# A change to a kernel

A Trainium2 kernel in raw Bass. Each change is traced through the code before it is run; then its result is given, and at the end why.

## The inputs

From the reference program:

~~~python
D_MODEL = 1024
BATCH = 1
SEQ = 256
DEPTH = 2
GRID_W = 64
CTX_LEN = 256
N_MIXERS = 3
HEAD_DIM = 64
ROPE_BASE = 10000.0
ROPE_PAIRS_PER_AXIS = HEAD_DIM // 4
Q_BLOCK = 128
NORM_EPS = 1e-6
NEG_INF = -1e30
DIFF_HEADS = D_MODEL // (2 * HEAD_DIM)
NA_HEADS = D_MODEL // HEAD_DIM
NA_KH_MAX = 8
NA_KW = 16
SWA_HEADS = D_MODEL // HEAD_DIM
SWA_KV_HEADS = SWA_HEADS // 4
SWA_WINDOW = 128
D_FF = 2816
CONV_W = 3
N_LAYERS_A = (DEPTH + N_MIXERS - 1) // N_MIXERS
N_LAYERS_B = (DEPTH + N_MIXERS - 2) // N_MIXERS
N_LAYERS_C = (DEPTH + N_MIXERS - 3) // N_MIXERS
N_BRANCH = 4
BRANCH_WIDTH = D_MODEL // N_BRANCH
NSA_HEADS = BRANCH_WIDTH // HEAD_DIM
NSA_CMP_LEN = 32
NSA_CMP_STRIDE = 16
NSA_CMP_HIDDEN = 2 * HEAD_DIM
NSA_SEL_LEN = 64
NSA_N_SEL = 16
NSA_WINDOW = 512
NSA_FORCE_BONUS = 1.0e4
POOL_WINDOWS = (2, 4, 8, 16)
POOL_GROUP = BRANCH_WIDTH // len(POOL_WINDOWS)
CONV_WIDTH = 3
FOX_HEADS = BRANCH_WIDTH // HEAD_DIM
ROPE_THETA = 500000.0
ROPE_DIM = HEAD_DIM // 4
def setup_inputs(seed=0):
    out = dict(first_inputs(seed))
    for name, value in second_inputs(seed + 1).items():
        if name != "x":
            out[name + "_2"] = value
    return out
def setup_inputs(seed=0):
    import zlib
    import numpy as np
    out = dict(_drawn_inputs(seed))
    spreads = {}
    factors = {'cmp_pos_2': 4.752, 'cmp_b1_2': 23.454, 'cmp_b2_2': 8.0}
    for name, (base, spread) in spreads.items():
        noise = np.random.default_rng([zlib.crc32(name.encode()), seed]).standard_normal(out[name].shape)
        drawn = base * np.exp(spread * noise) if base else spread * noise
        out[name] = __import__('jax').numpy.asarray(drawn.astype(out[name].dtype))
    for name, factor in factors.items():
        out[name] = (out[name] * factor).astype(out[name].dtype)
    return out
~~~

## The kernel

This version passes the check below. Parts that the changes do not touch are left out, as marked.

~~~python
from contextlib import ExitStack
import concourse.bass as bass
import numpy as np
from concourse import mybir
F32 = mybir.dt.float32
F32R = mybir.dt.float32r
U32 = mybir.dt.uint32
ALU = mybir.AluOpType
ACT = mybir.ActivationFunctionType
AX = mybir.AxisListType.X
P = 128
D = 1024
DT = 8
FF = 2816
FT = 22
HALF_FT = 11
# ... lines 17 to 53 left out
SM, NSM = small_plan()
# ... lines 55 to 89 left out
    for names, ps in ((("c2", "s2"), t.astype(f)), (("cmpc", "cmps"), (np.arange(16) * 16 + 31).astype(f))):
# ... lines 91 to 117 left out
    def add(key, pool_every=1, run=True):
# ... lines 119 to 161 left out
        for key, ks in at.items():
# ... lines 163 to 207 left out
        return 8, 144
    return 8, 256
def unit_products(key):
    kind, l = key[0], key[1]
    if kind == "br":
# ... lines 213 to 218 stand in the diff
SHAPE = [unit_shape(k) for k in KEYS]
GEMM_BEFORE = {}
gemm_count = 0
for key_ in RUNS:
    GEMM_BEFORE[key_] = gemm_count
    gemm_count += unit_products(key_)
def product(key, j=0):
    return GEMM_BEFORE[key] + j + 1
def product_end(v):
    return GEMM_BEFORE[KEYS[v]] + unit_products(KEYS[v])
SPLIT_UNITS = [v for v, k_ in enumerate(KEYS) if k_[0] != "ada"]
SPLIT_AT = {v: u for u, v in enumerate(SPLIT_UNITS)}
def lo_plan():
# ... lines 232 to 234 left out
    for v in range(NU):
        if v not in SPLIT_AT:
            value.append(None)
            continue
# ... lines 239 to 247 left out
    ends = (0, (nk + 1) // 2 * n, nk * n)
    return ends[h], ends[h + 1]
NORM_T = {0: 512, 1: 512, 2: 512, 3: 256, 5: 256, 6: 256, 7: 256}
NORM_AT = {n: a for a, n in enumerate(NORM_T)}
PRESUM = {n: 0 if n in (0, 5) else 6 for n in NORM_T}
# ... lines 253 to 264 stand in the diff
def sums_before(n):
    return sum(SUMS[a] for a in NORM_T if a < n)
def presums_before(n):
    return sum(max(PRESUM[a] - 1, 0) for a in NORM_T if a < n)
def split_base(n):
    return DT * sum(SPLIT_HALVES[:SPLIT_NORMS.index(n)])
def bass_two_block_decoder(nc, wstream, first, small, consts, late, rpb, xin, out):
    ctx = ExitStack()
    with ctx:
# ... lines 274 to 277 left out
        SMALL = sb("SMALL", [P, NSM])
        CONST = sb("CONST", [P, NCO])
        X = sb("X", [P, DT, 512])
# ... lines 281 to 283 left out
        NH = sb("NH", [P, DT, 512], F32R)
        NL = sb("NL", [P, DT, 512], F32R)
# ... lines 286 to 291 left out
        STAT = sb("STAT", [P, 12, 20])
# ... lines 293 to 296 left out
        Q, K, V, HH, HL = [None] * 2, [None] * 2, [None] * 2, [None] * 2, [None] * 2
        with ExitStack() as scope:
            Q[0] = sb("Q0", [P, DT, 512], F32, scope)
            K[0] = sb("K0", [P, DT, 512], F32, scope)
# ... lines 301 to 306 left out
        with ExitStack() as scope:
# ... lines 308 to 310 left out
            BI = sb("BI", [P, 2, 2, 16, 64], F32, scope)
# ... lines 312 to 331 left out
        bank = [SC[:, i, :] for i in range(4)]
        bank += [ctx.enter_context(nc.psum_tensor(f"ps{i}", [P, 512], F32))[:, :] for i in range(4, 8)]
        NB, AB = bank[6], bank[7]
        def small_at(name, a, n=1):
            if name in LATE:
                return LATEC[:, LATE[name] + a:LATE[name] + a + n]
            return SMALL[:, SM[name] + a:SM[name] + a + n]
# ... lines 339 to 361 left out
        w_hi, w_lo_v, w_lo_p, gemm = (sem(n) for n in ("w_hi", "w_lo_v", "w_lo_p", "gemm"))
        c_silu, c_zero, lam_v, lam_exp = (sem(n) for n in ("c_silu", "c_zero", "lam_v", "lam_exp"))
        ada_row, ada_fin, ada_par, amod = (sem(n) for n in ("ada_row", "ada_fin", "ada_par", "amod"))
        x_res, x_sq, x_sq_v, sq_acc, sq_sum, g_pair = (
            sem(n) for n in ("x_res", "x_sq", "x_sq_v", "sq_acc", "sq_sum", "g_pair"))
# ... lines 367 to 369 left out
        qk_sb, rot_v, rot_c, v_sb = (sem(n) for n in ("qk_sb", "rot_v", "rot_c", "v_sb"))
        att_qk, att_mask, att_max, att_exp, att_r, att_tr, att_pt, att_pv, att_o = (
# ... lines 372 to 379 left out
        raw_hi, raw_lo, raw_copy, raw_rs, x_gain = (sem(n) for n in ("raw_hi", "raw_lo", "raw_copy", "raw_rs", "x_gain"))
# ... lines 381 to 389 left out
        def load_unit(e, v):
            size = SHAPE[v][0] * SHAPE[v][1]
            if v >= 3 and v - 3 not in SPLIT_AT:
                e.wait_ge(gemm, product(KEYS[v - 3]))
# ... lines 394 to 399 left out
        def split_hi(e, u):
# ... lines 401 to 404 left out
            if u >= 3:
                e.wait_ge(gemm, product_end(SPLIT_UNITS[u - 3]))
            for h in range(2):
                a, z = cut(v, h)
                e.activation(WH[:, u % 3, a:z], RAW[:, v % 3, a:z], ACT.Copy).then_inc(w_hi, 1)
# ... lines 410 to 419 left out
        def weights(key):
            v = UNIT_OF[key]
            nk, n = SHAPE[v]
            view = lambda t: t[:, SPLIT_AT[v] % 3, 0:nk * n].rearrange("p (k n) -> p k n", k=nk)
            return v, view(WH), view(WL)
        def wait_weights(e, v, k):
            nk = SHAPE[v][0]
            for h, first in enumerate((0, (nk + 1) // 2)):
                if k == first:
                    e.wait_ge(w_lo_p if LO_ON_POOL[v][h] else w_lo_v, LO_VALUE[v][h])
        def mm3(e, o, lh, ll, rh, rl, start, stop):
            e.matmul(o, lh, rh, start=start, stop=False)
            e.matmul(o, lh, rl, start=False, stop=False)
            return e.matmul(o, ll, rh, start=False, stop=stop)
# ... lines 434 to 454 left out
        def dve_ada(e, b):
            l, t = b // 3, 16 * (b % 3)
            bias = small_at("adab", 48 * l + t, 16).rearrange("p (j q) -> p j q", j=4).unsqueeze(3)
# ... lines 458 to 494 left out
        def dve_first(e, j):
            bias = SMALL[:, SM["adab"] + j:SM["adab"] + j + 16:8].unsqueeze(2).to_broadcast([P, 2, 2])
# ... lines 497 to 511 left out
        def act_square(e, n, m):
            if n == 0:
                e.wait_ge(d_x[m // 4], 16)
            else:
                e.wait_ge(x_res, x_ready(n, m))
                if m >= 2:
                    wait_sq_taken(e, n, m - 2)
                else:
                    before = [a for a in NORM_T if a < n][-1]
                    if before == 0:
                        e.wait_ge(sq_sum, 1)
                    else:
                        wait_sq_taken(e, before, DT - 2 + m)
            e.activation(sq_tile(n, m), X[:, m, 0:NORM_T[n]], ACT.Square).then_inc(x_sq, 1)
# ... lines 526 to 573 left out
        def dve_double_gain(e):
# ... lines 575 to 580 left out
            e.tensor_tensor(G12[:, :], g, small_at("normg", 0, 8), ALU.mult).then_inc(g_pair, 1)
# ... lines 582 to 630 left out
        def act_norm(e, n, m, free):
            H, base = NORM_T[n] // 256, split_base(n)
            if m == 0 and free:
                e.wait_ge(gemm, free)
# ... lines 635 to 638 left out
            for v, a, z in halves(n):
                e.wait_ge(n_scaled, base + m * H + v + 1)
                if n >= 4:
                    e.activation(NH[:, m, a:z], TMP[:, m % 3, a:z], ACT.Copy).then_inc(n_hi, 1)
                    continue
                e.activation(NH[:, m, a:z], TMP[:, m % 3, a:z], ACT.Identity,
                             bias=norm_shift(n, m, v)).then_inc(n_hi, 1)
                if m % 2:
                    e.wait_ge(n_hi, base + m * H + v + 1)
                    e.activation(TMP[:, m % 3, a:z], TMP[:, m % 3, a:z], ACT.Identity,
                                 bias=norm_shift(n, m, v)).then_inc(n_shift, 1)
# ... lines 650 to 660 left out
        def pool_norm_lo(e, n, m):
            H, base = NORM_T[n] // 256, split_base(n)
            for v, a, z in halves(n):
# ... lines 664 to 666 left out
                e.tensor_tensor(NL[:, m, a:z], TMP[:, m % 3, a:z], NH[:, m, a:z].bitcast(F32),
                                ALU.subtract).then_inc(n_lo_p, 1)
        XH, XL = NH[:, :, 256:512], NL[:, :, 256:512]
        def act_raw_hi(e, l, m):
            e.wait_ge(x_res, x_ready(5 + l, m))
            if l == 0 and m == 0:
                e.wait_ge(g_pair, 4)
            e.activation(XH[:, m, :], X[:, m, 0:256], ACT.Copy, scale=norm_gain(5 + l, m, 0)).then_inc(raw_hi, 1)
        def dve_raw_lo(e, l, m):
            e.wait_ge(raw_hi, 8 * l + m + 1)
            e.scalar_tensor_tensor(out=XL[:, m, :], in0=X[:, m, 0:256], scalar=norm_gain(5 + l, m, 0),
                                   in1=XH[:, m, :].bitcast(F32), op0=ALU.mult, op1=ALU.subtract).then_inc(raw_lo, 1)
# ... lines 679 to 691 left out
        def pe_wide(e, key, outs, T, xh, xl, wait_x, abreast=False):
            v, wh, wl = weights(key)
            nk = SHAPE[v][0]
            if abreast:
                for k in range(nk):
                    wait_weights(e, v, k)
                    wait_x(k)
                    for j, o in enumerate(outs):
                        mm = mm3(e, o, wh[:, k, P * j:P * j + P], wl[:, k, P * j:P * j + P], xh[:, k, 0:T],
                                 xl[:, k, 0:T], k == 0, k == nk - 1)
                        if k == nk - 1:
                            mm.then_inc(gemm, 1)
                return
            for j, o in enumerate(outs):
                for k in range(nk):
                    if j == 0:
                        wait_weights(e, v, k)
# ... lines 709 to 715 stand in the diff
            for k in ks:
                wait_weights(e, v, k)
                wait_x(e, k)
                for j, o in enumerate(outs):
                    mm = mm3(e, o[:, :], wh[:, k, P * j:P * j + P], wl[:, k, P * j:P * j + P], NH[:, k, :], NL[:, k, :],
                             k == 0, k == DT - 1)
                    if k == DT - 1:
                        mm.then_inc(gemm, 1)
        def pe_tiles(e, key, b, js, ks, xh, xl, wait_x):
            v, wh, wl = weights(key)
            for k in ks:
                wait_weights(e, v, k)
                wait_x(k)
                for j in js:
                    o = b[:, 256 * j:256 * j + 256]
                    w = slice(P * j, P * j + P)
                    e.matmul(o, wh[:, k, w], xh[:, k, 0:256], start=k == 0 and j == 0, stop=False, skip_group_check=True)
                    e.matmul(o, wh[:, k, w], xl[:, k, 0:256], start=False, stop=False, skip_group_check=True)
                    mm = e.matmul(o, wl[:, k, w], xh[:, k, 0:256], start=False, stop=k == DT - 1, skip_group_check=True)
            return mm
        def pe_halves(e, key, b, wait_x):
            pe_tiles(e, key, b, (0, 1), range(DT), NH, NL, wait_x).then_inc(gemm, 1)
        def pe_tall(e, key, banks_, n, wait_x):
            v, wh, wl = weights(key)
            for q in range(2 * len(banks_)):
                o = banks_[q // 2][:, 256 * (q % 2):256 * (q % 2) + n]
                for k in range(8):
# ... lines 743 to 745 left out
                    c = slice(q * P, q * P + P)
                    mm = mm3(e, o, NH[:, k, c], NL[:, k, c], wh[:, k, 0:n], wl[:, k, 0:n], k == 0, k == 7)
                if q % 2 == 1:
                    mm.then_inc(gemm, 1)
        def nothing(k):
# ... lines 751 to 759 left out
        def pe_qkv(e, l):
            n = 2 * l
            late_ada = iter(range(DT))
            for u, i in enumerate(QKV_ORDER[l]):
                b = qk_slot(u)
                if l == 0 and u < 3:
                    continue
                if u >= 3:
                    e.wait_ge(qk_sb, qk_outputs_before(l, u - 2))
                if l == 1:
                    for k in QKV_ADA.get(("qkv", 1, i), ()):
# ... lines 771 to 774 left out
                wait_x = (lambda k: pe_wait_norm(e, n, k)) if u == 0 else nothing
                if l == 1 and i < 4:
                    pe_wide(e, ("qkv", l, i), [bank[b][:, 0:256], bank[b][:, 256:512]], 256, NH, NL, wait_x)
                else:
                    pe_wide(e, ("qkv", l, i), [bank[b][:, :], bank[b + 1][:, :]], 512, NH, NL, wait_x, u == 0)
                if l == 0:
                    for _ in range((0, 0, 0, 2, 2, 2, 1, 1)[i]):
                        pe_ada(e, 1, next(late_ada))
            for i in range(4):
                b = qk_slot(8 + i)
                if l == 0 and i == 1:
# ... lines 786 to 793 stand in the diff
                key = ("qkv", l, i)
                split_hi(e, ahead(key))
                b, isq = qk_slot(u), i < 4
                dst, scale = (Q[l], 0.125) if isq else (K[l], 1.0)
                if l == 1 and isq:
                    e.wait_ge(gemm, product(key))
                    e.activation(dst[:, 2 * i:2 * i + 2, :], pair(bank[b]), ACT.Copy, scale=scale).then_inc(qk_sb, 1)
                else:
                    for j in range(2):
                        m = 2 * (i % 4) + j
                        o = bank[b + j]
                        e.wait_ge(gemm, product(key, j))
                        if l == 1:
                            e.activation(dst[:, m, :], o[:, :], ACT.Copy, scale=scale).then_inc(qk_sb, 1)
                            if (u, j) == (3, 1):
                                load_bias(e, 1)
                            continue
                        n = 2 * u + j
                        e.activation(dst[:, m, 256:512], o[:, 256:512], ACT.Copy, scale=scale).then_inc(qk_sb, 1)
# ... lines 813 to 815 left out
                        e.activation(TMP[:, n % 4, 0:256], o[:, 0:256], ACT.Copy, scale=scale).then_inc(qk_sb, 1)
                if l == 0 and i == 7:
                    act_ada_row(e, 1)
                if l == 1 and u == 4:
                    act_ada_row(e, 5)
            for i in range(4):
# ... lines 822 to 827 stand in the diff
                if l == 1 and i == 2:
                    e.activation(STAT[:, 11, 16:17], ONE, ACT.Exp)
                if l == 0 or i < 3:
                    split_hi(e, ahead(key))
        def dve_qkv(e, l):
            for u, i in enumerate(QKV_ORDER[l]):
                split_lo(e, ahead(("qkv", l, i)), False)
                dst = Q[0] if i < 4 else K[0]
                for j in range(2 if l == 0 else 0):
                    n, m = 2 * u + j, 2 * (i % 4) + j
                    a, s = TMP[:, n % 4, 0:256], TMP[:, n % 4, 256:512]
                    e.wait_ge(qk_sb, 2 * n + 2)
# ... lines 840 to 848 left out
            for i in range(3 if l else 4):
                split_lo(e, ahead(("qkv", l, 8 + i)), False)
        def pool_qkv(e, l):
            for u, i in enumerate(QKV_ORDER[l]):
                split_lo(e, ahead(("qkv", l, i)), True)
                dst = Q[0] if i < 4 else K[0]
                for j in range(2 if l == 0 else 0):
                    n, m = 2 * u + j, 2 * (i % 4) + j
                    e.wait_ge(qk_sb, 2 * n + 2)
                    e.tensor_tensor(dst[:, m, 0:256], TMP[:, n % 4, 0:256], const_at("c1", 0, 256),
                                    ALU.mult).then_inc(rot_c, 1)
            if l == 1:
                pool_bias(e, 1, 0)
                pool_bias(e, 1, 1)
            for i in range(3 if l else 4):
                split_lo(e, ahead(("qkv", l, 8 + i)), True)
# ... lines 865 to 888 left out
        def pe_diff(e):
            for n in range(DIFF_STEPS):
                for age, j in each_step(n, 10, 32):
# ... lines 892 to 903 left out
                    if age == 4:
# ... lines 905 to 909 left out
                        mm.then_inc(att_tr, 1)
                    if age == 0:
                        if j == 0:
                            e.wait_ge(v_sb, 8)
                        if j % 4 == 0:
                            e.wait_ge(qk_sb, 2 * (8 + h) + 2)
                            e.wait_ge(rot_v, 3 * (8 + h) + 3)
                        if j >= 2:
                            e.wait_ge(att_exp, 2 * (j - 1))
                        for i in range(2):
                            ps = slice(64 * i, 64 * i + 64)
                            e.matmul(bank[2 * (j % 2) + i][:, 0:nk], Q[0][ps, h, qt * P:qt * P + P], K[0][ps, h, k0:512],
                                     start=True, stop=True).then_inc(att_qk, 1)
# ... lines 923 to 926 left out
                if 33 <= n < 37:
                    if n == 33:
                        e.wait_ge(att_exp, 62)
                    pe_abreast(e, ("wo", 0, 0), [bank[0], bank[1]], (n - 33,), pe_wait_heads)
        def act_diff(e):
            e.wait_ge(rot_c, 16)
            for n in range(DIFF_STEPS):
                for age, j in each_step(n, 11, 32):
                    h, qt, k0, nk = diff_job(j)
                    if age == 11 and qt == 3:
                        e.wait_ge(o_tr, h + 1)
                        if h == 0:
                            e.wait_ge(gemm, product(("qkv", 0, 11), 1))
                            e.wait_ge(lam_v, 7)
                        e.activation(NH[:, h, :], AB[:, :], ACT.Copy, scale=LAMV[:, 1:2]).then_inc(o_hi, 1)
                    if age == 7:
# ... lines 943 to 945 left out
                        e.activation(JUNK[:, :], TMP[:, 7 + h % 2, qt * P:qt * P + P], ACT.Square,
                                     accum_out=STAT[:, 8 + h % 2, qt:qt + 1]).then_inc(o_sq, 1)
                    if age == 4:
                        e.wait_ge(att_tr, j + 1)
                        if j >= 2:
                            e.wait_ge(att_pv, j - 1)
                        e.activation(TMP[:, j % 2, 0:nk], bank[4][:, 0:nk], ACT.Copy).then_inc(att_pt, 1)
                    if age == 1:
                        if j >= 3:
                            wait_mix(e, j - 3)
                        if j >= 4:
                            e.wait_ge(att_tr, j - 3)
                        e.wait_ge(att_max, j + 1)
                        for i in range(2):
                            e.activation(PP[:, j % 4 if i == 0 else 4 + j % 3, 0:nk], bank[2 * (j % 2) + i][:, 0:nk],
                                         ACT.Exp, bias=STAT[:, j % 8, i:i + 1],
                                         accum_out=STAT[:, j % 8, 2 + i:3 + i]).then_inc(att_exp, 1)
                if n == 10:
                    act_ada_row(e, 2)
        def dve_diff(e):
            for n in range(DIFF_STEPS):
                for age, j in sorted(each_step(n, 11, 32), key=lambda x: (x[0] != 6, x[0])):
                    h, qt, k0, nk = diff_job(j)
                    S = lambda a, z: STAT[:, j % 8, a:z]
                    T = lambda a, z: STAT[:, 8 + h % 2, a:z]
                    if age == 1:
                        e.wait_ge(att_qk, 2 * j + 2)
                        e.tensor_reduce(S(0, 2), SC[:, 2 * (j % 2):2 * (j % 2) + 2, 0:nk], AX, ALU.max,
                                        negate=True).then_inc(att_max, 1)
                    if age == 3:
                        e.wait_ge(att_exp, 2 * j + 2)
# ... lines 977 to 990 left out
                    if age == 8 and qt == 3:
                        e.wait_ge(o_sq, 4 * h + 4)
                        e.tensor_scalar(T(8, 12), T(0, 4), 1.0 / P, EPS, ALU.mult, ALU.add).then_inc(o_ms, 1)
# ... lines 994 to 1000 left out
        def pool_diff(e):
            for n in range(DIFF_STEPS):
                for age, j in each_step(n, 11, 32):
                    h, qt, k0, nk = diff_job(j)
                    if age == 3 and j in POOL_MIX:
                        p0, p1 = PP[:, j % 4, 0:nk], PP[:, 4 + j % 3, 0:nk]
                        e.wait_ge(att_r, 2 * j + 2)
                        e.tensor_tensor(p1, p1, STAT[:, j % 8, 6:7].to_broadcast([P, nk]), ALU.mult).then_inc(mix_p, 1)
                        e.wait_ge(mix_p, 2 * POOL_MIX.index(j) + 1)
                        e.tensor_tensor(p0, p0, p1, ALU.add).then_inc(mix_p, 1)
                    if age == 8 and qt == 3:
                        e.wait_ge(o_ms, h + 1)
                        e.tensor_tensor(STAT[:, 8 + h % 2, 16:20], STAT[:, 8 + h % 2, 8:12], MHALF.to_broadcast([P, 4]),
                                        ALU.pow).then_inc(o_rs, 1)
                    if age == 9 and qt == 3:
                        e.wait_ge(o_rs, h + 1)
                        o4 = TMP[:, 7 + h % 2, :].rearrange("p (q w) -> p q w", q=4)
                        e.tensor_tensor(o4, o4, STAT[:, 8 + h % 2, 16:20].unsqueeze(2).to_broadcast([P, 4, P]),
                                        ALU.mult).then_inc(o_norm, 1)
        QK1, EXP1, R1, PV1, PT1, TR1, MAX1, SC1, OL1 = 64, 64, 64, 32, 32, 32, 32, 24, 8
        NA_STEPS = 22
        def na_pair(p):
            return p // 2, p % 2
        def na_p(p, e2):
            return (PA if p % 4 < 2 else TMP)[:, 2 * (p % 2) + e2, :]
        def na_pt(p, e2):
            return TMP[:, 4 + 2 * (p % 2) + e2, :]
# ... lines 1028 to 1035 left out
                p0 = 64 * (r % 2)
                e.dma_start(BR[p0:p0 + 64, r // 2, :, :], src).then_inc(d_bias, 16)
        def pool_bias(e, ch, qt):
            rev = bass.AP(BR[:, :, :, :].tensor, 1024 * qt + 63, [[2048, P], [64, 16], [-1, 64]])
            e.wait_ge(d_bias, 64 * (ch + 1))
            if ch >= 2:
# ... lines 1042 to 1047 stand in the diff
                if 0 <= p < 16:
                    for e2 in range(2):
                        e.wait_ge(mix_p, SC1 + 2 * p + e2 + 1)
                        if p:
                            e.wait_ge(att_pt, PT1 + 2 * p + e2 - 1)
                        for k in range(4):
                            c = slice(k * P, k * P + P)
                            mm = e.transpose(bank[4 + e2][:, c], na_p(p, e2)[:, c], IDENT)
                        mm.then_inc(att_tr, 1)
# ... lines 1057 to 1062 stand in the diff
                    for k in range(4):
                        for e2 in range(2):
                            c = (2 * m + e2) * 64
                            mm = e.matmul(na_out(p)[64 * e2:64 * e2 + 64, :], V[1][:, k, c:c + 64],
# ... lines 1067 to 1083 stand in the diff
                    split_hi(e, SPLIT_AT[UNIT_OF["wo", 1, 1]])
                p = n - 4
                if 0 <= p < 16:
                    for e2 in range(2):
                        e.wait_ge(att_tr, TR1 + 2 * p + e2 + 1)
                        if p >= 2:
                            e.wait_ge(att_pv, PV1 + p - 1)
                        e.activation(na_pt(p, e2), bank[4 + e2][:, :], ACT.Copy).then_inc(att_pt, 1)
                p = n - 6
                if 0 <= p < 16:
                    m, qt = na_pair(p)
                    e.wait_ge(att_pv, PV1 + p + 1)
                    if p == 0:
# ... lines 1097 to 1109 stand in the diff
                if 0 <= p < 16:
                    m, qt = na_pair(p)
                    ch = m // 2
                    e.wait_ge(bias_sb, 2 * ch + 2)
                    for e2 in range(2):
                        b, r = bank[2 * (p % 2) + e2], 4 * ((2 * m + e2) % 4)
                        bias = BI[:, ch % 2, qt, r:r + 4, :].rearrange("p r c -> p (r c)")
                        e.wait_ge(att_qk, QK1 + 2 * p + e2 + 1)
                        e.tensor_tensor(b[:, 0:256], b[:, 0:256], bias, ALU.add).then_inc(att_mask, 1)
                        e.wait_ge(att_mask, 2 * p + e2 + 1)
                        e.tensor_reduce(STAT[:, p % 8, e2:e2 + 1], b[:, :], AX, ALU.max, negate=True).then_inc(att_max, 1)
                p = n - 2
                if 0 <= p < 16:
                    e.wait_ge(att_exp, EXP1 + 2 * p + 2)
                    e.reciprocal(STAT[:, p % 8, 4:6], STAT[:, p % 8, 2:4]).then_inc(att_r, 1)
                p = n - 6
                if 0 <= p < 16:
                    m, qt = na_pair(p)
                    c = slice(qt * P, qt * P + P)
                    e.wait_ge(o_hi, OL1 + p + 1)
                    e.tensor_tensor(NL[:, m, c], na_out(p), NH[:, m, c].bitcast(F32), ALU.subtract).then_inc(o_lo, 1)
                if n == 18:
                    split_lo(e, SPLIT_AT[UNIT_OF["wo", 1, 1]], False)
        def pool_na(e):
            for n in range(NA_STEPS):
                p = n - 2
                if 0 <= p < 16:
                    e.wait_ge(att_r, R1 + p + 1)
# ... lines 1138 to 1145 stand in the diff
            e.wait_ge(o_lo, k + 1)
        def pe_wait_pairs(e, k):
            e.wait_ge(o_lo, OL1 + 2 * k + 2)
        def pe_wo(e, l):
            T, n = (512, 1) if l == 0 else (256, 3)
            for i in range(4):
                wait_x = (pe_wait_heads if l == 0 else lambda k: pe_wait_pairs(e, k)) if i == 0 else nothing
                if l == 0:
                    b = qk_slot(i)
                    if i == 3:
                        e.wait_ge(x_res, x_ready(1, 1))
                    if i == 0:
                        pe_abreast(e, ("wo", l, i), [bank[b], bank[b + 1]], range(4, DT), wait_x)
# ... lines 1159 to 1165 stand in the diff
            if l == 0:
                pe_ada(e, 3, 0)
            pe_sums(e, n, 6)
            if l == 0:
                pe_ada(e, 3, 1)
# ... lines 1171 to 1173 left out
        def act_wo(e, l):
            n = 1 + 2 * l
            for i in range(4):
                if l or i < 3:
                    split_hi(e, ahead(("wo", l, i)))
                act_square(e, n, 2 * i)
                act_square(e, n, 2 * i + 1)
        def dve_residual(e, l, p, m, T, o):
            for v in range(T // 256):
                c = slice(256 * v, 256 * v + 256)
                e.scalar_tensor_tensor(out=X[:, m, c], in0=o[:, c], scalar=ada_param(l, p, m, v), in1=X[:, m, c],
                                       op0=ALU.mult, op1=ALU.add).then_inc(x_res, 1)
        def dve_wo(e, l):
            T = 512 if l == 0 else 256
            for i in range(4):
                if l or i < 3:
                    split_lo(e, ahead(("wo", l, i)), False)
                if i == 0:
                    e.wait_ge(ada_par, ada_done(l, 2))
                for j in range(2):
                    if l == 0:
# ... lines 1195 to 1202 stand in the diff
                    pool_presum(e, n, m)
        def pool_wo(e, l):
            for i in range(4):
                if l or i < 3:
                    split_lo(e, ahead(("wo", l, i)), True)
# ... lines 1208 to 1219 left out
        def pe_ffn(e, l):
            T, ring = (512, 3) if l == 0 else (256, 6)
            for c, js in chunks(l):
                for jj, j in enumerate(js):
# ... lines 1224 to 1226 left out
                    elif c == 1:
                        e.wait_ge(x_res, 16 + 4 * jj + 8)
                    wait_x = (lambda k: pe_wait_norm(e, 1 + 2 * l, k)) if j == 0 else nothing
                    outs = [b[:, :] for b in up_banks(l, jj)]
                    if l == 0 and c == 0:
                        for k in UP_ADA.get(("up", 0, jj), ()):
# ... lines 1233 to 1238 left out
                    if l == 1 and j == 0:
                        pe_halves(e, ("up", l, j), bank[0], wait_x)
                    else:
                        pe_wide(e, ("up", l, j), outs, T, NH, NL, wait_x, j == 0)
                pe_down(e, l, c)
        def pe_down(e, l, c):
            T, nj, U0 = (512, HALF_FT, HALF_FT * c) if l == 0 else (256, FT, 22)
            for m in range(DT):
# ... lines 1247 to 1252 left out
                if m >= 6:
                    if l == 1:
                        e.wait_ge(x_res, x_ready(5, m - 6))
                    elif c == 1:
                        e.wait_ge(x_res, x_ready(2, m - 6))
                    else:
                        e.wait_ge(x_res, 16 + 2 * (m - 6) + 2)
                for half in range(nj // HALF_FT):
                    v, wh, wl = weights(("down", l, c if l == 0 else half, m))
# ... lines 1262 to 1268 left out
                    mm.then_inc(gemm, 1)
# ... lines 1270 to 1276 left out
        def act_gate(e, l, U):
# ... lines 1278 to 1281 left out
            if l == 0:
                e.wait_ge(up_mul, U + 1)
                if U >= HALF_FT:
                    e.wait_ge(gemm, product(("down", 0, 0, 7)))
                e.activation(HH[0][:, jj, :], acc_tile(l, U, 0), ACT.Copy).then_inc(h_hi, 1)
        def act_ffn(e, l):
            for c, js in chunks(l):
                for jj, j in enumerate(js):
# ... lines 1290 to 1293 left out
                    for s in range(2):
                        col = 44 * l + j + FT * s
                        e.wait_ge(gemm, product(key, s) if l == 0 else product(key))
                        if U >= 3:
                            e.wait_ge(h_lo, U - 2)
                        e.activation(acc_tile(l, U, s), up_banks(l, jj)[s][:, :], ACT.Identity,
                                     scale=small_at("fconv", (3 * l + 1) * 44 + j + FT * s),
                                     bias=small_at("fconvb", col)).then_inc(up_aff, 1)
# ... lines 1302 to 1320 left out
        def dve_ffn(e, l):
            T = 512 if l == 0 else 256
            for c, js in chunks(l):
# ... lines 1324 to 1341 left out
                for m in range(DT):
# ... lines 1343 to 1347 left out
                    e.wait_ge(gemm, product(key))
# ... lines 1349 to 1490 left out
        def act_plain(e, l, name, dst, scale=1.0):
# ... lines 1492 to 1518 left out
        def act_head(e, l):
# ... lines 1520 to 1538 left out
            for a in range(3):
                e.activation(CMIX[a], CUM, ACT.Identity, scale=const_at("rows", 3 * a),
                             bias=const_at("rows", 3 * a + 2)).then_inc(fx_a, 1)
            act_plain(e, l, "vf", VF[:, :, :])
        def dve_head(e, l):
# ... lines 1544 to 1547 left out
            for kind in range(2):
                for par in range(2):
                    ps = slice(64 * par, 64 * par + 64)
# ... lines 1551 to 1604 left out
        def pe_compress_up(e, l):
            e.wait_ge(flat_lo, 3 * l + 3)
            e.wait_ge(x_res, X_BASE[6 + l])
            for kind in range(2):
                v, wh, wl = weights(("cmp", l, kind))
# ... lines 1610 to 1650 left out
        def dve_compress_down(e, l):
# ... lines 1652 to 1662 left out
            for h in range(4):
                ps = slice(32 * h, 32 * h + 15)
# ... lines 1665 to 1684 left out
        def pe_causal_qk(e, l, i):
# ... lines 1686 to 1694 left out
            for n, h in enumerate(HEADS if qt == 0 else (0, 1, 2, 3)):
                ps = slice(64 * (h % 2), 64 * (h % 2) + 64)
# ... lines 1697 to 1736 left out
        def act_causal_exp(e, l, i):
# ... lines 1738 to 1741 left out
            for g in range(4 // per):
                e.wait_ge(att_max, MAX_BASE + g0 + g + 1)
                for a in range(per):
                    h = HEADS[g * per + a]
                    e.activation(TMP[:, p_tiles(qt)[g], a * nk:a * nk + nk],
                                 causal_banks(qt)[g][:, a * nk:a * nk + nk], ACT.Exp, bias=STAT[:, i, h:h + 1],
                                 accum_out=STAT[:, i, 4 + h:5 + h]).then_inc(att_exp, 1)
# ... lines 1749 to 1806 left out
        def pe_cmp_qk(e, l, qt):
# ... lines 1808 to 1811 left out
            for h in (0, 2, 1, 3):
                ps = slice(64 * (h % 2), 64 * (h % 2) + 64)
# ... lines 1814 to 1913 left out
        def dve_pool_sums(e, l):
            w4, w8, c = PW[:, 0, :], PW[:, 1, :], 11 * l
            ps = slice(64, 128)
# ... lines 1917 to 1924 left out
        def dve_pool_means(e, l):
            w8, c = PW[:, 1, :], 11 * l
            ps, lo = slice(64, 128), slice(0, 64)
# ... lines 1928 to 1961 left out
        def dve_conv_u(e, l):
            e.wait_ge(sb_copy, copied(l, "conv_x"))
            e.wait_ge(gemm, product(unit_key(l, "conv_c")))
# ... lines 1965 to 1985 left out
        def act_merge(e, l, n, j):
# ... lines 1987 to 1989 left out
            e.activation(M[:, n % 2, 2 * j:2 * j + 2, :], pair(ring_bank(f"m{n}{j}")), ACT.Tanh,
                         scale=0.5).then_inc(m_tanh, 1)
# ... lines 1992 to 2017 left out
        def pe_branch(e, l, n):
            i = MERGE_ORDER[n]
            v, wh, wl = weights(branch_key(l, n))
            e.wait_ge(z_lo, z_value(l, i))
            if n == 0:
                e.wait_ge(att_o, O_BASE + 8 * l + 8)
                e.wait_ge(att_exp, EXP_BASE + 24 * l + 24)
                e.wait_ge(att_pt, TR_BASE + 11 * l + 11)
            for mp in range(4):
# ... lines 2027 to 2037 left out
                mm.then_inc(gemm, 1)
# ... lines 2039 to 2045 left out
        def act_split_sum(e, l, mp):
            if mp == 0:
                e.wait_ge(gemm, product(unit_key(l, "m33")))
            e.wait_ge(acc_v, 4 * l + mp + 1)
            e.activation(NH[:, 2 * mp:2 * mp + 2, 0:256], acc_pair(mp), ACT.Copy).then_inc(acc_hi, 1)
# ... lines 2051 to 2055 left out
        def dve_branch(e, l, n):
            if n < 3:
                split_lo(e, ahead(branch_key(l, n)), False)
            for mp in range(4):
                v = 16 * l + 4 * n + mp + 1
                msl, b, x = M[:, n % 2, 2 * mp:2 * mp + 2, :], pair(bank[3 + mp]), wide2(TMP[:, XT[mp], :])
                e.wait_ge(gemm, product(branch_key(l, n), mp))
                e.wait_ge(m_tanh, v)
                if n == 0:
                    e.scalar_tensor_tensor(out=acc_pair(mp), in0=msl, scalar=1.0, in1=b, op0=ALU.add,
                                           op1=ALU.mult).then_inc(br_v, 1)
                    continue
# ... lines 2068 to 2091 left out
        def pe_out(e, l):
# ... lines 2093 to 2095 left out
                    mp = k // 2
                    e.wait_ge(acc_lo_p if mp < 2 else acc_lo_v, 2 * l + mp % 2 + 1)
            for i in range(4):
                b = bank[i % 2]
                if i < 2:
# ... lines 2101 to 2107 stand in the diff
            if l == 1:
                pe_sums(e, n, 6)
                pe_sums(e, n, 7)
# ... lines 2111 to 2127 stand in the diff
                                       op1=ALU.add).then_inc(x_res, 1)
# ... lines 2129 to 2137 stand in the diff
                pool_presum_pair(e, 6 + l, i)
        def pe_layer(e, l):
            pe_head(e, l)
            pe_compress_up(e, l)
            pe_gates(e, l, 1)
            pe_compress_sum(e, l)
# ... lines 2144 to 2327 left out
        def pe_piece(e, u, k):
            v, wh, wl = weights(("qkv", 0, u))
            wait_weights(e, v, k)
            pe_wait_norm(e, 0, k)
            for j in range(2):
                mm = mm3(e, bank[qk_slot(u) + j][:, :], wh[:, k, P * j:P * j + P], wl[:, k, P * j:P * j + P],
                         NH[:, k, :], NL[:, k, :], k == 0, k == DT - 1)
                if k == DT - 1:
                    mm.then_inc(gemm, 1)
# ... lines 2337 to 2349 left out
        def act_start(e):
# ... lines 2351 to 2354 left out
            e.activation(CB[:, :, 0:2].rearrange("p k v -> p v k"),
                         small_at("c", 0, 16).rearrange("p (v k) -> p v k", v=2), ACT.Silu).then_inc(c_silu, 1)
            e.wait_ge(lam_v, 4)
            e.activation(LAMV[:, 4:6], LAMV[:, 2:4], ACT.Exp).then_inc(lam_exp, 1)
# ... lines 2359 to 2364 left out
        def dve_start(e):
# ... lines 2366 to 2393 left out
            e.tensor_scalar(LAMV[:, 1:2], small_at("subln", 0), 1.0 - LAM_INIT, None, ALU.mult).then_inc(lam_v, 1)
        def pool_start(e):
            pool_rsqrt(e, 0)
            split_lo(e, 0, True)
            pool_norm_lo(e, 0, 1)
            split_lo(e, 1, True)
            pool_norm_lo(e, 0, 3)
# ... lines 2401 to 2408 stand in the diff
            act_norm_all(e, n)
        def act_norm_all(e, n):
            for m in range(DT):
                act_norm(e, n, m, NORM_FREE[n])
        def dve_finish(e, n):
# ... lines 2414 to 2420 left out
        def _(e):
            for a in range(2):
                e.dma_start(X[:, 4 * a:4 * a + 4, :], xin[:, 4 * a:4 * a + 4, :]).then_inc(d_x[a], 16)
# ... lines 2424 to 2434 left out
            for v in range(3, NU):
                load_unit(e, v)
                if KEYS[v] == ("wo", 1, 3):
                    load_bias(e, 2)
                    load_bias(e, 3)
            for a in range(4):
                e.wait_ge(x_res, X_BASE[8] + a + 1)
                e.dma_start(out[:, 2 * a:2 * a + 2, :], X[:, 2 * a:2 * a + 2, 0:256]).then_inc(d_out, 16)
            e.wait_ge(d_out, 64)
        @block.scalar
        def _(e):
# ... lines 2446 to 2452 left out
            e.wait_ge(gemm, product(("down", 0, 1, 7)))
# ... lines 2454 to 2539 left out
    for n, key in enumerate(KEYS):
# ... lines 2541 to 2635 left out
~~~

## The check

Each version is built for the chip and then run in the instruction-level simulator with its race detector on. The run must end, and the outputs must be finite and agree with the reference within bounds. A version can fail by a data race, a semaphore race, a deadlock, NaN or inf, wrong values, a read of memory that it has not written, or a refusal by the build. The simulator fills memory that was never written with NaN and refuses most reads of bytes that still belong to an earlier tile. The race detector takes semaphore waits and drains, with what follows from them, as order. Queue order serves between TensorE's matmuls and transposes, except in the row-tile case below; on another engine it does not order a compute instruction's write after an earlier compute instruction's read, whatever the distance. It also counts as data races, when nothing orders them, two engines on one PSUM bank and 32-partition quadrant, reads included; two matmuls from different row tiles of one tiling mode into one bank and quadrant; and two Pool instructions in which different Q7 cores both read or both write the same 16 partitions, the cores being counted from each operand's start partition. A wait on an engine's compute instruction covers its earlier compute instructions. Most reads of SBUF or PSUM bytes last written under another tensor's name are refused, padding included.

## Change 1, to the kernel above

~~~diff
--- before.py
+++ after.py
@@ -213,6 +213,8 @@
         return 4
     if kind == "qkv":
         return 1 if l == 1 and key[2] < 4 else 2
+    if key in (("wo", 1, 3), ("out", 0, 3), ("out", 1, 3)):
+        return 2
     if kind in ("wo", "up"):
         return 2 if l == 0 else 1
     return 1
@@ -253,12 +255,12 @@
 SUMS = {n: 1 if n == 0 else DT - PRESUM[n] + (1 if PRESUM[n] else 0) for n in NORM_T}
 SPLIT_NORMS = (0, 1, 2, 3, 5, 6)
 SPLIT_HALVES = (2, 2, 2, 1, 1, 1)
-X_BASE = (None, 0, 32, 48, None, 56, 72, 76, 80)
+X_BASE = (None, 0, 32, 48, None, 56, 72, 77, 82)
 def x_ready(n, m):
     if n in (1, 2):
         return X_BASE[n] + 2 * m + 2
     if n in (6, 7):
-        return X_BASE[n] + m // 2 + 1
+        return X_BASE[n] + (m // 2 + 1 if m < 7 else 5)
     return X_BASE[n] + m + 1
 def sq_ready(n, m):
     return m // 2 + 1 if n == 0 else 4 + 8 * (NORM_AT[n] - 1) + m + 1
@@ -709,7 +711,7 @@
                         wait_x(k)
                     mm = mm3(e, o, wh[:, k, P * j:P * j + P], wl[:, k, P * j:P * j + P], xh[:, k, 0:T],
                              xl[:, k, 0:T], k == 0, k == nk - 1)
-                if T == 512 or j == 1:
+                if j == 1 or unit_products(key) == 2:
                     mm.then_inc(gemm, 1)
         def pe_abreast(e, key, outs, ks, wait_x):
             v, wh, wl = weights(key)
@@ -786,8 +788,11 @@
                     pe_ada_turn(e, 1)
                 if i < 3:
                     e.wait_ge(qk_sb, qk_outputs_before(l, 8 + i - 2))
+                elif l == 0:
+                    e.wait_ge(v_sb, 2)
                 else:
-                    e.wait_ge(v_sb, 8 * l + 2)
+                    pe_last_values(e)
+                    continue
                 pe_tall(e, ("qkv", l, 8 + i), [bank[b], bank[b + 1]], 256, nothing)
         def act_qkv(e, l):
             for u, i in enumerate(QKV_ORDER[l]):
@@ -822,6 +827,8 @@
                 key = ("qkv", l, 8 + i)
                 b = qk_slot(8 + i)
                 for q in range(2):
+                    if l == 1 and i == 3:
+                        act_na_exp(e, q)
                     e.wait_ge(gemm, product(key, q))
                     e.activation(V[l][:, 2 * q:2 * q + 2, 256 * i:256 * i + 256], pair(bank[b + q]),
                                  ACT.Copy).then_inc(v_sb, 1)
@@ -1042,6 +1049,34 @@
                 e.wait_ge(att_mask, 8 * (ch - 1))
             e.tensor_tensor(BI[:, ch % 2, qt, :, :], rev, const_at("mna", 0, 64).unsqueeze(1).to_broadcast([P, 16, 64]),
                             ALU.add).then_inc(bias_sb, 1)
+        def pe_na_qk(e, p):
+            m, qt = na_pair(p)
+            if p == 0:
+                e.wait_ge(v_sb, 12)
+                e.wait_ge(qk_sb, 44)
+            elif p == 1:
+                e.wait_ge(v_sb, 14)
+            else:
+                e.wait_ge(att_exp, EXP1 + 2 * p - 2)
+            for e2 in range(2):
+                ps = slice(64 * e2, 64 * e2 + 64)
+                e.matmul(bank[2 * (p % 2) + e2][:, :], Q[1][ps, m, qt * P:qt * P + P], K[1][ps, m, :], start=True,
+                         stop=True).then_inc(att_qk, 1)
+        def pe_last_values(e):
+            key = ("qkv", 1, 11)
+            v, wh, wl = weights(key)
+            for q in range(4):
+                pe_na_qk(e, q)
+                if q == 0:
+                    e.wait_ge(v_sb, 10)
+                o = bank[4 + q // 2][:, 256 * (q % 2):256 * (q % 2) + 256]
+                c = slice(q * P, q * P + P)
+                for k in range(8):
+                    if q == 0:
+                        wait_weights(e, v, k)
+                    mm = mm3(e, o, NH[:, k, c], NL[:, k, c], wh[:, k, :], wl[:, k, :], k == 0, k == 7)
+                if q % 2 == 1:
+                    mm.then_inc(gemm, 1)
         def pe_na(e):
             for n in range(NA_STEPS):
                 p = n - 4
@@ -1057,6 +1092,8 @@
                 p = n - 5
                 if 0 <= p < 16:
                     m, qt = na_pair(p)
+                    if p == 0:
+                        e.wait_ge(v_sb, 16)
                     e.wait_ge(att_pt, PT1 + 2 * p + 2)
                     if p >= 2:
                         e.wait_ge(o_lo, OL1 + p - 1)
@@ -1067,17 +1104,21 @@
                                           na_pt(p, e2)[:, k * P:k * P + P], start=k == 0, stop=k == 3)
                     mm.then_inc(att_pv, 1)
                 p = n
-                if p < 16:
-                    m, qt = na_pair(p)
-                    if p == 0:
-                        e.wait_ge(v_sb, 16)
-                        e.wait_ge(qk_sb, 44)
-                    if p >= 2:
-                        e.wait_ge(att_exp, EXP1 + 2 * p - 2)
-                    for e2 in range(2):
-                        ps = slice(64 * e2, 64 * e2 + 64)
-                        e.matmul(bank[2 * (p % 2) + e2][:, :], Q[1][ps, m, qt * P:qt * P + P], K[1][ps, m, :], start=True,
-                                 stop=True).then_inc(att_qk, 1)
+                if 4 <= p < 16:
+                    pe_na_qk(e, p)
+                if n in NA_FILL:
+                    if n == 17:
+                        e.wait_ge(att_exp, EXP1 + 30)
+                    pe_tiles(e, ("wo", 1, 0), bank[0], (0, 1), NA_FILL[n], NH, NL, lambda k: pe_wait_pairs(e, k))
+        NA_FILL = {17: (0, 1), 18: (2, 3), 19: (4,), 20: (5,)}
+        def act_na_exp(e, p):
+            m, qt = na_pair(p)
+            if p >= 4:
+                e.wait_ge(att_tr, TR1 + 2 * p - 6)
+            for e2 in range(2):
+                e.wait_ge(att_max, MAX1 + 2 * p + e2 + 1)
+                e.activation(na_p(p, e2), bank[2 * (p % 2) + e2][:, :], ACT.Exp, bias=STAT[:, p % 8, e2:e2 + 1],
+                             accum_out=STAT[:, p % 8, 2 + e2:3 + e2]).then_inc(att_exp, 1)
         def act_na(e):
             for n in range(NA_STEPS):
                 if n == 17:
@@ -1097,13 +1138,8 @@
                         e.wait_ge(gemm, product(("qkv", 1, 11), 1))
                     e.activation(NH[:, m, qt * P:qt * P + P], na_out(p), ACT.Copy).then_inc(o_hi, 1)
                 p = n - 1
-                if 0 <= p < 16:
-                    if p >= 4:
-                        e.wait_ge(att_tr, TR1 + 2 * p - 6)
-                    for e2 in range(2):
-                        e.wait_ge(att_max, MAX1 + 2 * p + e2 + 1)
-                        e.activation(na_p(p, e2), bank[2 * (p % 2) + e2][:, :], ACT.Exp, bias=STAT[:, p % 8, e2:e2 + 1],
-                                     accum_out=STAT[:, p % 8, 2 + e2:3 + e2]).then_inc(att_exp, 1)
+                if 2 <= p < 16:
+                    act_na_exp(e, p)
         def dve_na(e):
             for n in range(NA_STEPS):
                 p = n - 1
@@ -1138,8 +1174,8 @@
                     for e2 in range(2):
                         e.tensor_tensor(na_p(p, e2), na_p(p, e2), STAT[:, p % 8, 4 + e2:5 + e2].to_broadcast([P, 512]),
                                         ALU.mult).then_inc(mix_p, 1)
-                if n in (4, 5, 8, 9):
-                    pool_bias(e, 2 if n < 8 else 3, n % 4)
+                if n in (4, 5, 10, 11):
+                    pool_bias(e, 2 if n < 8 else 3, n % 2)
         def pe_wait_heads(e, k):
             if k == 6:
                 pe_out_turn(e, 7)
@@ -1159,7 +1195,15 @@
                     else:
                         pe_wide(e, ("wo", l, i), [bank[b][:, :], bank[b + 1][:, :]], 512, NH, NL, nothing)
                 else:
-                    pe_halves(e, ("wo", l, i), bank[i], wait_x)
+                    if i == 0:
+                        pe_tiles(e, ("wo", 1, 1), bank[1], (0, 1), range(6), NH, NL, wait_x)
+                        pe_tiles(e, ("wo", 1, 0), bank[0], (0, 1), (6, 7), NH, NL, wait_x).then_inc(gemm, 1)
+                    elif i == 1:
+                        pe_tiles(e, ("wo", 1, 1), bank[1], (0, 1), (6, 7), NH, NL, nothing).then_inc(gemm, 1)
+                    elif i == 2:
+                        pe_halves(e, ("wo", 1, 2), bank[2], nothing)
+                    else:
+                        pe_wide(e, ("wo", 1, 3), [bank[3][:, 0:256], bank[4][:, 0:256]], 256, NH, NL, nothing)
                 for m in range(2 * i - 2, 2 * i):
                     if m >= 0:
                         pe_sums(e, n, m)
@@ -1195,8 +1239,8 @@
                         e.wait_ge(gemm, product(("wo", l, i), j))
                         dve_residual(e, l, 2, 2 * i + j, T, bank[qk_slot(i) + j])
                     else:
-                        e.wait_ge(gemm, product(("wo", l, i)))
-                        dve_residual(e, l, 2, 2 * i + j, T, bank[i][:, 256 * j:256 * j + 256])
+                        e.wait_ge(gemm, product(("wo", l, i), j if i == 3 else 0))
+                        dve_residual(e, l, 2, 2 * i + j, T, bank[3 + j] if i == 3 else bank[i][:, 256 * j:256 * j + 256])
         def pool_presum_pair(e, n, i):
             for m in (2 * i, 2 * i + 1):
                 if 1 <= m < PRESUM[n]:
@@ -2101,7 +2145,10 @@
                     e.wait_ge(m_tanh, 16 * l + 15 + i)
                 else:
                     e.wait_ge(x_res, X_BASE[n] + i - 1)
-                pe_halves(e, ("out", l, i), b, wait_x if i == 0 else nothing)
+                if i < 3:
+                    pe_halves(e, ("out", l, i), b, wait_x if i == 0 else nothing)
+                else:
+                    pe_wide(e, ("out", l, i), [b[:, 0:256], bank[2][:, 0:256]], 256, NH, NL, nothing)
                 if i:
                     pe_sums(e, n, 2 * i - 2)
                     pe_sums(e, n, 2 * i - 1)
@@ -2111,17 +2158,29 @@
         def act_out(e, l):
             for i in range(4):
                 split_hi(e, ahead(("out", l, i)))
-                for m in (2 * i, 2 * i + 1):
-                    act_square(e, 6 + l, m)
-                for m in (2 * i, 2 * i + 1):
-                    if l == 0:
-                        act_raw_hi(e, 1, m)
-                    else:
-                        e.activation(X[:, m, 0:256], X[:, m, 0:256], ACT.Copy,
-                                     scale=small_at("fng", m)).then_inc(x_gain, 1)
+                ms = (2 * i, 2 * i + 1)
+                for group in [ms] if i < 3 else [(m,) for m in ms]:
+                    for m in group:
+                        act_square(e, 6 + l, m)
+                    for m in group:
+                        if l == 0:
+                            act_raw_hi(e, 1, m)
+                        else:
+                            e.activation(X[:, m, 0:256], X[:, m, 0:256], ACT.Copy,
+                                         scale=small_at("fng", m)).then_inc(x_gain, 1)
         def dve_out(e, l):
             for i in range(4):
                 split_lo(e, ahead(("out", l, i)), False)
+                if i == 3:
+                    for m in (6, 7):
+                        x = X[:, m, 0:256]
+                        e.wait_ge(gemm, product(("out", l, i), m - 6))
+                        e.scalar_tensor_tensor(out=x, in0=bank[m - 5][:, 0:256], scalar=0.5, in1=x, op0=ALU.mult,
+                                               op1=ALU.add).then_inc(x_res, 1)
+                        if l == 0:
+                            for a in (4, 5) if m == 6 else (6, 7):
+                                dve_raw_lo(e, 1, a)
+                    continue
                 x = X[:, 2 * i:2 * i + 2, 0:256]
                 e.wait_ge(gemm, product(("out", l, i)))
                 e.scalar_tensor_tensor(out=x, in0=pair(bank[i % 2]), scalar=0.5, in1=x, op0=ALU.mult,
@@ -2129,9 +2188,6 @@
                 if l == 0 and i:
                     dve_raw_lo(e, 1, 2 * i - 2)
                     dve_raw_lo(e, 1, 2 * i - 1)
-            if l == 0:
-                dve_raw_lo(e, 1, 6)
-                dve_raw_lo(e, 1, 7)
         def pool_out(e, l):
             for i in range(4):
                 split_lo(e, ahead(("out", l, i)), True)
@@ -2401,8 +2457,8 @@
             split_lo(e, 2, True)
             pool_norm_lo(e, 0, 5)
             pool_norm_lo(e, 0, 7)
-        NORM_FREE = {0: 0, 1: product(("wo", 0, 3), 1), 2: product(("up", 0, 21), 1), 3: product(("wo", 1, 3)),
-                     5: product(("up", 1, 21)), 6: product(("out", 0, 3))}
+        NORM_FREE = {0: 0, 1: product(("wo", 0, 3), 1), 2: product(("up", 0, 21), 1), 3: product(("wo", 1, 3), 1),
+                     5: product(("up", 1, 21)), 6: product(("out", 0, 3), 1)}
         def pe_finish(e, n):
             pe_rs_rows(e, n)
         def act_finish(e, n):
~~~

### Trace

1. The hunks, in order.
- `unit_products`: `("wo",1,3)`, `("out",0,3)`, `("out",1,3)` now count 2 on `gemm`.
- `X_BASE` for n = 7, 8 becomes 77, 82; `x_ready` for n in (6, 7) gives base + 5 at m = 7.
- `pe_wide`: the increment condition becomes `j == 1 or unit_products(key) == 2`.
- `pe_qkv`: the l = 1, i = 3 case goes to `pe_last_values`.
- `act_qkv`: `act_na_exp(e, q)` precedes each copy of the last V unit.
- New `pe_na_qk`, `pe_last_values`; `pe_na` has p = 0..3 removed, a `v_sb` 16 wait moved to the pv stage, and `NA_FILL` tiles into bank[0].
- `act_na` starts its exps at p = 2.
- `pool_na`: the late biases move to n = 10, 11.
- `pe_wo`, `dve_wo`: wo split over banks 0, 1, 2, 3 and 4.
- `pe_out`, `act_out`, `dve_out`: the last unit is split over b and bank[2].
- `NORM_FREE`: second products for 3 and 6.

2. `gemm` counts. For `pe_wide`, the old rule incremented for j = 0 when T == 512. The T = 512 users are l = 0 qkv, wo and up, and l = 1 K (i ≥ 4); all have `unit_products` 2. At T = 256, l = 1 Q and up have 1, and wo 3 and out 3 have 2. Branch, gate and other units are not shown going through this with T = 512. The counts agree.

3. `x_res` counts. Out of l = 0: three pair increments and two single ones make 5, so 72 + 5 = 77, and 77 + 5 = 82. `x_ready(6, 6)` = 72 + 4 and `x_ready(6, 7)` = 77. The sync engine's output waits `X_BASE[8] + a + 1`: with X_BASE[8] = 82 this would be 83..86. Is `x_res` raised that high? X_BASE[8] was 80 before, while n = 7 ended at 80, so entry 8 is for the final scaling and its increments (84 total) come in left-out lines. The base 82 equals the end of n = 7, so that is consistent. `pe_out` at i = 2, 3 waits `X_BASE[n] + i - 1`, 1 and 2: pair increments, unchanged.

4. PE order at the end of qkv. `pe_last_values` runs q = 0..3, each preceded by `pe_na_qk(q)`. Banks for scores: p = 0 uses 0 and 1, p = 1 uses 2 and 3, p = 2 uses 0 and 1, p = 3 uses 2 and 3. V uses banks 4 and 5. Which banks did the earlier V units use? The old code's i = 3 used `bank[qk_slot(11)]`, and the ACT code still reads `bank[b + q]` with b = `qk_slot(8 + i)`. The old waits suggest a three-slot rotation: u = 3 waits for outputs of u - 2 (exclusive count), meaning slot of u - 3. So slots are 0, 2, 4 by u mod 3: u = 8 at 4, u = 9 at 0, u = 10 at 2, u = 11 at 4. That matches the new 4 and 5. `qk_slot` itself is unseen.

5. Does p = 0's `v_sb` 12 cover bank 0 and 1 reads? l = 0 gives 8 increments; l = 1 unit i = 0 gives 9, 10 (banks 4, 5), i = 1 gives 11, 12 (banks 0, 1), i = 2 gives 13, 14 (banks 2, 3). The waits 12, 14 and 10 each cover the right slots. `qk_sb` 44: l = 0 gives 32, l = 1 gives 4 Q and 8 K, total 44; all Q and K are covered.

6. Cycle check. PE q = 2 waits `att_exp` EXP1 + 2, produced by `act_na_exp(0)`, which runs before the ACT wait on `gemm` product(key, 0). That wait is met after PE q = 1 finishes. The exp 0 needs `att_max` MAX1 + 2 from DVE at `dve_na` n = 1, after `dve_qkv` and `bias_sb` ≥ 2 from `pool_qkv`. Do DVE and Pool finish qkv without needing the last V? `split_lo` for i in range(3) depends on `split_hi` and thus `gemm` of units three back. `ahead(("qkv",1,10))` is about two units on, whose slot was freed by a unit before 11; `split_hi(ahead(...))` runs on ACT for i < 3 only. If ahead is two, unit 10 prepares wo 0 (in slot of unit 9): `product_end` of 9, fine. PE q = 3 needs exp of p = 1 (EXP1 + 4), which ACT issues after the V copy at q = 0, needing `gemm` after q = 1. PE has done q = 1, and the copy writes V with bank 4. DVE p = 1 needs only `att_qk`. No cycle.

7. DVE's order: n = 1 handles p = 0, n = 2 p = 1 then r of p = 0, n = 3 p = 2 then r of p = 1 (exp EXP1 + 4), n = 4 p = 3. p = 2 needs PE q = 2. All progress.

8. `act_na` loop: at n = 1, 2 nothing; at n = 3, p = 2. Its exp writes `na_p(2)` in TMP 0 and 1. Earlier exps p = 0, 1 write PA. PA was previously first written after all `v_sb`; is PA aliased to something the last V products read? They read NH, NL and WH/WL. PA is allocated in left-out lines (312 to 331). Old exp p = 0 already came after `v_sb` 16 through PE's wait, which followed all qkv matmuls. Now PA's writes at p = 0 and 1 overlap the last V product. In which scope is PA? If PA shared memory with NH or NL, the later `o_hi` writes would clash with it as well, and NH/NL are top-level. PA could overlie l = 0's Q0/K0, dead since attention 0; `att_qk` is long past. The allocation is unprinted.

9. NH writes: `act_na` p = n - 6 = 0 waits `gemm` product(("qkv",1,11),1) before writing NH, so the V readers are done. NL writes on DVE follow `o_hi`, hence that. TMP is written by exps p = 2, 3; last readers of those TMP tiles before are norm and FFN stages, all earlier than qkv. JUNK is not involved. Bias buffers: `pool_bias` 0, 1 as before.

10. pv stage: `v_sb` 16 at p = 0 (n = 5). Transposes at n = 4 write banks 4 and 5 after `mix_p` SC1 + 1, SC1 + 2. Was bank 4, 5 read by ACT's V copies? `v_sb` 16 used to be waited at n = 0 by PE; now the transpose for p = 0 runs at n = 4, before the n = 5 wait.
Before it in `pe_na`, n = 4 begins with the transposes, then `pe_na_qk(4)`. So: what orders ACT's read of `pair(bank[4])` (q = 0) and `pair(bank[5])` (q = 1) before transpose p = 0? PE waits so far: at q = 3 `att_exp` EXP1 + 4, met by `act_na_exp(1)`, which comes after the q = 0 copy in ACT's queue; a wait on an engine's compute instruction covers its earlier compute instructions, so bank 4's read is ordered. The q = 1 copy comes after `act_na_exp(1)`.
The transposes for p = 0 wait `mix_p` SC1 + 1 and + 2, from Pool after `att_r` R1 + 1, from DVE's reciprocal at n = 2, after `att_exp` EXP1 + 2.

11. Does DVE's chain reach further? `att_r` R1 + 1 is at DVE n = 2, after the n = 2 part p = 1's max. None depends on ACT's q = 1 copy, nor on exp 2. Bank 5's copy waits `gemm` after PE's q = 3 product. PE then goes to `pe_na` n = 4, e2 = 0 transposes into bank 4, then e2 = 1: `mix_p` SC1 + 2, already met by Pool long before. The `if p:` wait on `att_pt` is skipped for p = 0. So the transposes write bank[5] immediately behind the V product in bank 5, while ACT is reading bank 5.

12. Could `pair(bank[b + q])` or another wait close this? `act_qkv` copies V from `bank[b + 1]`, which `pe_last_values` sets as `bank[4 + 1]`. For n = 0..3 the pv and transpose parts have negative p, and `4 <= p` blocks qk; `NA_FILL` begins at 17. The lines at the head of `pe_na` between `for n` and the first `if` are visible as `p = n - 4`. The removed block held `e.wait_ge(v_sb, 16)` at n = 0, ahead of every transpose; its replacement is at n = 5. No printed wait closes the gap. Data consequence: V's half 2..3 for columns 768.. would be overwritten or collide.

13. The remainder. `NA_FILL` at 17 waits exp EXP1 + 30: p = 14's exps, bank 0 free; k = 0, 1 need o_lo for pairs 0, 1. Bank 1 at `pe_wo` is likewise freed. Banks 3 and 4 in wo 3: bank 3 was last read by exp p = 15, covered through `o_lo` of pair 7; bank 4 by `att_pt` of p = 15, covered by the last pv wait. `pool_bias` for ch = 2 at n = 4, 5 passes qt 0, 1, and n = 10, 11 gives 0, 1; `att_mask` 16 is reached by p = 7 at DVE n = 8, before bias 3 is needed at p = 12. DVE's `bank[m - 5]` reads banks 1 and 2 in `dve_out`, matching b = bank[1] and bank[2]. Whether the sums' bank users clash is in left-out lines.

14. Weighing. Counts, bases and the wait graph close. The moved `v_sb` 16 wait leaves PE's p = 0 transpose into bank 5 unordered against ACT's last V copy from bank 5, on every schedule. The race detector is expected to report this as a data race on PSUM bank 5 before any value is compared.

Verdict before the run: it fails with a data race (chance of passing: 7 in 100).

### Result

The version failed with a data race.

~~~text
PsumBankConflict: PSUM bank conflict (core 0): Activation READ(ps5) and the earlier PE WRITE(ps5) both use PSUM bank 5, partitions 0-31, and nothing orders them: the earlier instruction is PE instruction #3924 and engine Activation is only synchronized with PE instructions through #3916.
Prior Instruction I-11472 :  PE Matmult out=[dt.float32@ps5_set+384:[[512, 128], [1, 128]]] in=[dt.float32@CONST_set:[[1083, 128], [1, 128]], dt.float32@PA_set+896:[[2048, 128], [1, 128]]] start_tensor_calc=True stop_tensor_calc=True is_transpose=True tile_size=(128, 128) tile_position=(0, 0)  update:S[att_tr]++1
Current Instruction I-1983 : ACT Activation wait:S[gemm]>=152 out=[dt.float32@V1_set+2816:[[4096, 128], [1024, 2], [1, 256]]] in=[dt.float32@ps5_set:[[512, 128], [1, 512]], 0, 1, 0] func=ActivationFunctionType.Copy  update:S[v_sb]++1
~~~

## Trying a fix

Steps 10 to 12 found this fault. PE #3924, writing `ps5_set+384`, is the e2 = 1, k = 3 transpose of p = 0 from `PA`; ACT's copy at `gemm` 152 is the q = 1 read of bank 5, synchronized with PE only through #3916. The `v_sb` 16 wait must precede those transposes.

~~~diff
--- before.py
+++ after.py
@@ -1086,4 +1086,6 @@
                         if p:
                             e.wait_ge(att_pt, PT1 + 2 * p + e2 - 1)
+                        else:
+                            e.wait_ge(v_sb, 16)
                         for k in range(4):
                             c = slice(k * P, k * P + P)
@@ -1093,6 +1095,4 @@
                 if 0 <= p < 16:
                     m, qt = na_pair(p)
-                    if p == 0:
-                        e.wait_ge(v_sb, 16)
                     e.wait_ge(att_pt, PT1 + 2 * p + 2)
                     if p >= 2:
~~~

Both last V copies now finish before the p = 0 transposes touch banks 4 and 5, and the later pv matmuls inherit the wait. ACT's final copy needs only `act_na_exp(1)` and the second V product, both already fed by PE, so no cycle arises; the count is 8 + 8 = 16. The early scores and exps stay. The risk is a later fault in the split `wo` or `out` units, whose bank users and sums are partly left out. Chance of passing: 77 in 100.

The patched version passed the check.

The run confirms that the race on bank 5 is gone and that no second fault showed; it was not run on a chip. The patch cures the fault. At e2 = 0 it orders more than needed, since 16 also holds bank 4's transposes behind the bank 5 copy. "must precede" is too strong: an `att_exp` wait at EXP1 + 6 before them would also follow that copy on ACT.

## Why change 1 failed

The rule is in the check and in the Trainium skill's PSUM page: two engines on one bank and quadrant must be kept apart. Before the change, `e.wait_ge(v_sb, 16)` stood in the p = 0 score block, ahead of every transpose, and so kept PE out of banks 4 and 5 until ACT had copied V. A chip can be harmed too, by a collision error, wrong reads, or V values overwritten by transposes (not run).

The trace in hindsight. The forecast before the first run was right, and by the real cause. Steps 10 to 12 decided it. At least two side remarks are wrong, and neither of the two touches the finding. Step 6 takes `bias_sb` ≥ 2 from `pool_qkv`, but the printed `pool_qkv` calls `pool_bias` only for ch = 1; the first two increments belong to ch = 0, whose calls are likely in left-out lines. Step 3's "84 total" is the end count of the old base 80; with base 82 the last output wait is 86, as its own 83..86 says.

The counts recompute: `v_sb` 8 + 8 = 16, `qk_sb` 32 + 4 + 8 = 44.

Step 4's slot rule and step 6's "If ahead is two" rest on left-out lines, as do the final scaling's increments in step 3 and the place of PA in step 8. "already met by Pool long before" in step 11 is a guess about timing that the finding does not need. The message settles bank 5, and the pass of the patched version, with only the `v_sb` lines altered, settles for the simulator the doubts on PA, slots and counts. The trace named no second fault.

To carry over. When a wait moves to a later point on the same engine, list every instruction now issued ahead of it and check whether any touches memory, such as a PSUM bank, that the wait used to protect. Follow each remaining wait to the exact instruction it covers on the other engine, bank by bank.
